# A change to a kernel

A Trainium2 kernel in Tile. Each change is traced through the code before it is run; then its result is given, and at the end why.

## The inputs

From the reference program:

~~~python
D_MODEL = 1024
BATCH = 1
SEQ = 1024
DEPTH = 1
ML_H = 4
ML_HD = D_MODEL // 8
ML_W = ML_H * ML_HD
ML_CONV = 4
ML_CHUNK = 64
ATT_H = 8
ATT_KV = 2
ATT_HD = 64
ATT_W = ATT_H * ATT_HD
WINDOW = 128
ATT_BLOCK = WINDOW
ROPE_THETA = 10000.0
MIX_W = ML_W + ATT_W
IN_COLS = 4 * ML_W + 2 * ML_H + ATT_W + 2 * ATT_KV * ATT_HD
D_FF = 2816
FFN_CONV = 3
N_MOD = 6
RMS_EPS = 1e-6
HEAD_DIM = 64
N_Q_HEADS = 8
N_KV_HEADS = 2
Q_PER_KV = N_Q_HEADS // N_KV_HEADS
ATTN_WIDTH = N_Q_HEADS * HEAD_DIM
KV_WIDTH = N_KV_HEADS * HEAD_DIM
ROPE_PAIRS = HEAD_DIM // 4
Q_BLOCK = 128
POOL_WINDOWS = (2, 4, 8, 16)
N_POOL_GROUPS = len(POOL_WINDOWS)
POOL_WIDTH = D_MODEL - ATTN_WIDTH
POOL_GROUP_DIM = POOL_WIDTH // N_POOL_GROUPS
MIX_WIDTH = ATTN_WIDTH + POOL_WIDTH
IN_WIDTH = ATTN_WIDTH + 2 * KV_WIDTH + POOL_WIDTH
D_FF_2 = ((8 * D_MODEL // 3 + 255) // 256) * 256
GRID_W = 64
EPS = 1e-6
_drawn_inputs = setup_inputs
def setup_inputs(seed=0):
    out = dict(first_inputs(seed))
    for name, value in second_inputs(seed + 1).items():
        if name != "x":
            out[name + "_2"] = value
    return out
def setup_inputs(seed=0):
    import zlib
    import numpy as np
    out = dict(_drawn_inputs(seed))
    spreads = {}
    factors = {'pre_mix_g': 3.751,
     'ml_conv_b': 8.0,
     'ml_i_b': 200.0,
     'ml_norm_g': 7.46,
     'attn_sinks': 8.0,
     'attn_norm_g': 4.042,
     'post_mix_g': 3.787,
     'pre_ffn_g': 2.773,
     'ffn_conv_b': 6.994,
     'post_ffn_g': 3.962,
     'norm1_g_2': 2.774,
     'q_norm_g_2': 8.0,
     'k_norm_g_2': 8.0,
     'pool_b_2': 6.442,
     'pool_scale_2': 3.127,
     'norm2_g_2': 7.709}
    for name, (base, spread) in spreads.items():
        noise = np.random.default_rng([zlib.crc32(name.encode()), seed]).standard_normal(out[name].shape)
        drawn = base * np.exp(spread * noise) if base else spread * noise
        out[name] = __import__('jax').numpy.asarray(drawn.astype(out[name].dtype))
    for name, factor in factors.items():
        out[name] = (out[name] * factor).astype(out[name].dtype)
    return out
~~~

## The kernel

This version passes the check below. Parts that the changes do not touch are left out, as marked.

~~~python
import math
from contextlib import ExitStack
import numpy as np
import concourse.bass as bass
import concourse.tile as tile
from concourse import mybir
F32 = mybir.dt.float32
F32R = mybir.dt.float32r
AF = mybir.ActivationFunctionType
ALU = mybir.AluOpType
AX = mybir.AxisListType
P = 128
D = 1024
S = 1024
NT = S // P
KD = D // P
FF = 2816
NP = FF // P
SLOT = 1056
NU, NW, NR = 17, 11, 3
EPS = 1e-6
NEG = -1e30
PRM = {"mlw": (0, 32), "mlb": (32, 8), "ffw": (40, 132), "ffb": (172, 44), "ang": (216, 4), "plb": (220, 4), "pls": (224, 4), "c": (228, 8), "gb": (236, 2)}
NPRM = 238
CST = {}
# ... lines 26 to 29 left out
NCST = _o
WINDOWS = (2, 4, 8, 16)
class Net:
    def __init__(self, tc, io):
        self.tc, self.nc, self.io = tc, tc.nc, io
        self.ctx = ExitStack()
        e = self.ctx.enter_context
        self.cp = e(tc.tile_pool(name="cp", bufs=1))
        self.hp = e(tc.tile_pool(name="hp", bufs=4))
        self.up = e(tc.tile_pool(name="up", bufs=NU))
        self.sp = e(tc.tile_pool(name="sp", bufs=4))
        self.ps = None
        self.dp = e(tc.tile_pool(name="dp", bufs=1, space=bass.MemoryType.DRAM))
        self.n_hi = 0
        self.uid = 0
    def nm(self, s):
        self.uid += 1
        return f"{s}_{self.uid}"
    def U(self, dt=F32, name="u"):
        return self.up.tile([P, SLOT], dt, tag="U", name=self.nm(name))
    def W(self, dt=F32, name="w"):
        return self.up.tile([P, SLOT], dt, tag="W", name=self.nm(name), bufs=NW)
    def R(self, name="r"):
        return self.up.tile([P, SLOT], F32, tag="R", name=self.nm(name), bufs=NR)
    def H(self, dt=F32R):
        return self.hp.tile([P, KD, 512], dt, tag="H", name=self.nm("h"))
    def Dps(self):
        return self.ps.tile([P, 1024], F32, tag="D", name=self.nm("d"), bufs=self.banks[0])
    def Mps(self):
        return self.ps.tile([P, 512], F32, tag="M", name=self.nm("m"), bufs=self.banks[1])
    def Fps(self):
        return self.ps.tile([P, 512], F32, tag="F", name=self.nm("f"), bufs=self.banks[2])
    def Sps(self):
        return self.ps.tile([P, 512], F32, tag="S", name=self.nm("s"), bufs=self.banks[3])
    def psum(self, d, m, f, s=0):
        if self.ps is not None:
            self.ps_ctx.close()
        self.ps_ctx = ExitStack()
        self.banks = (d, m, f, s)
        self.ps = self.ps_ctx.enter_context(self.tc.tile_pool(name=self.nm("ps"), bufs=1, space=bass.MemoryType.PSUM, reuse_waits="tile"))
    def small(self, n, name="s"):
        return self.sp.tile([P, n], F32, tag=f"s{n}", name=self.nm(name), bufs=12 if n <= 4 else 4)
    def split(self, hi, lo, src, eng=None):
        nc = self.nc
        if eng is None:
            eng = "act" if self.n_hi % 2 else "pool"
            self.n_hi += 1
        if eng == "act":
            nc.scalar.activation(hi, src, AF.Copy)
        elif eng == "dve":
            nc.vector.tensor_copy(hi, src)
        else:
            nc.gpsimd.tensor_scalar(hi, src, 1.0, 0.0, op0=ALU.mult, op1=ALU.add)
        nc.vector.tensor_tensor(lo, src, hi.bitcast(F32), op=ALU.subtract)
    def mm3(self, out, a, b, start, stop):
        nc = self.nc
        nc.tensor.matmul(out, a[0], b[0], start=start, stop=False)
        nc.tensor.matmul(out, a[0], b[1], start=False, stop=False)
        nc.tensor.matmul(out, a[1], b[0], start=False, stop=stop)
    def weights(self, items):
        self.w_items, self.w_raw, self.w_split, self.w_at = items, [], [], 0
    def w_load(self, upto):
        while len(self.w_raw) < min(upto, len(self.w_items)):
            ap = self.w_items[len(self.w_raw)]
            t = self.R("raw")
            self.nc.sync.dma_start(out=t[:, 0:ap.shape[1]], in_=ap)
            self.w_raw.append(t[:, 0:ap.shape[1]])
    def w_prep(self, upto):
        self.w_load(upto)
        while len(self.w_split) < min(upto, len(self.w_items)) and len(self.w_split) not in self.w_H:
            raw = self.w_raw[len(self.w_split)]
            n = raw.shape[1]
            hi, lo = self.W(F32R, "hi"), self.W(F32R, "lo")
            self.split(hi[:, 0:n], lo[:, 0:n], raw)
            self.w_split.append((hi[:, 0:n], lo[:, 0:n]))
    def w_next(self, ahead, raw_ahead=2):
        i = self.w_at
        self.w_at += 1
        self.w_prep(i + 1 + ahead)
        self.w_load(i + 1 + ahead + raw_ahead)
        return self.w_split[i]
    def rstd(self, ss, n, scale=1.0 / D, eps=EPS):
        r = self.small(n, "rstd")
        self.nc.gpsimd.tensor_scalar(r, ss, scale, eps, op0=ALU.mult, op1=ALU.add)
        self.nc.gpsimd.tensor_tensor(r, r, self.neghalf[:, 0:n], op=ALU.pow)
        return r
    def sumsq(self, src):
        ss = self.small(1, "ss")
        self.nc.scalar.activation(self.junk, src, AF.Square, accum_out=ss)
        return ss
    def to_hT(self, h, hT, n):
        nc = self.nc
        half, o = n // 4, (n % 4) * P
        hi, lo = hT[0][half], hT[1][half]
        for b in range(2):
            pt = self.Mps()
            for k in range(4):
                nc.tensor.transpose(pt[:, k * P:(k + 1) * P], h[:, (4 * b + k) * P:(4 * b + k + 1) * P], self.ident)
            ptv = pt.rearrange("p (k t) -> p k t", k=4)
            a, c = hi[:, 4 * b:4 * b + 4, o:o + P], lo[:, 4 * b:4 * b + 4, o:o + P]
            nc.scalar.activation(a, ptv, AF.Copy)
            nc.vector.tensor_tensor(c, ptv, a.bitcast(F32), op=ALU.subtract)
    def new_hT(self):
        hT = ([None, None], [None, None])
        return hT
    def hT_alloc(self, hT, half):
        hT[0][half] = self.H()
        hT[1][half] = self.H()
    def st(self, hT, n, k):
        o = (n % 4) * P
        return hT[0][n // 4][:, k, o:o + P], hT[1][n // 4][:, k, o:o + P]
    def mv(self, hT, half, k):
        return hT[0][half][:, k, :], hT[1][half][:, k, :]
    def form_a(self, hT, w):
        d = self.Dps()
        for half in range(2):
            for k in range(KD):
                ws = tuple(x[:, k * P:(k + 1) * P] for x in w)
                self.mm3(d[:, half * 512:(half + 1) * 512], ws, self.mv(hT, half, k), k == 0, k == KD - 1)
        return d
    def form_b(self, out, hT, n, w, per):
        N = out.shape[1]
        for k in range(KD):
            t, j = w[k // per], k % per
            self.mm3(out, self.st(hT, n, k), tuple(x[:, j * N:(j + 1) * N] for x in t), k == 0, k == KD - 1)
    def bvec(self, ap, n=1024, slot=None):
        t = (slot or self.U)(name="bv")
        self.nc.sync.dma_start(out=t[:, 0:n], in_=ap.partition_broadcast(P))
        return t[:, 0:n]
    def mod_acc(self, j):
        nc = self.nc
        acc = self.U(name="acc")[:, 0:1024]
        nc.gpsimd.memset(acc, 0.0)
        nc.sync.dma_start(out=acc[0:1], in_=self.io["b_ada"][j * D:(j + 1) * D].unsqueeze(0))
        return acc
    def mod_k(self, acc, j, k, slot):
        w = slot(name="ada")[:, 0:1024]
        self.nc.sync.dma_start(out=w, in_=self.io["w_ada"][k * P:(k + 1) * P, j * D:(j + 1) * D])
        self.nc.vector.scalar_tensor_tensor(acc, w, self.cact[:, k:k + 1], acc, op0=ALU.mult, op1=ALU.add)
# ... lines 169 to 184 left out
    def mod_steps(self):
        nc = self.nc
        for j, g, one in ((2, "post_mix_g", False), (4, "pre_ffn_g", True), (3, None, False), (5, "post_ffn_g", False)):
# ... lines 188 to 198 left out
            for half in range(2):
# ... lines 200 to 202 left out
                elif one:
                    nc.vector.scalar_tensor_tensor(a, p, 1.0, a, op0=ALU.add, op1=ALU.mult)
                else:
                    nc.vector.tensor_tensor(a, p, a, op=ALU.mult)
            nc.sync.dma_start(out=self.modr[j:j + 1, :], in_=acc[0:1])
            yield
    def step(self, gen, n=1):
        for _ in range(n):
            next(gen, None)
    def mod_row(self, j, slot=None):
        return self.bvec(self.modr[j, :], slot=slot)
    def weights_in_H(self):
        hi, lo = self.H(), self.H()
        out = []
        for i in range(4):
            self.w_load(self.w_at + 3)
            raw = self.w_raw[self.w_at]
            self.w_split.append(None)
            self.w_at += 1
            a, b = (x[:, 2 * i:2 * i + 2, :].rearrange("p a b -> p (a b)") for x in (hi, lo))
            self.split(a, b, raw)
            out.append((a, b))
        return out
    def run(self):
        nc, tc, io = self.nc, self.tc, self.io
        cst = self.cp.tile([P, NCST], F32, name="cst")
        prm = self.cp.tile([P, NPRM], F32, name="prm")
# ... lines 230 to 232 left out
        C = lambda n: cst[:, CST[n][0]:CST[n][0] + CST[n][1]]
        R = lambda n: prm[:, PRM[n][0]:PRM[n][0] + PRM[n][1]]
        self.C, self.prm_of = C, R
        self.ident, self.ones = C("ident"), C("ones")
        self.neghalf = self.cp.tile([P, 16], F32, name="neghalf")
        nc.gpsimd.memset(self.neghalf, -0.5)
        self.junk = self.cp.tile([P, 1024], mybir.dt.bfloat16, name="junk")
        self.modr = self.dp.tile([6, D], F32, name="modr")
        self.vmd = self.dp.tile([NT, P, 512], F32, name="vmd")
        self.ogd = self.dp.tile([NT, P, 512], F32, name="ogd")
        self.oad = self.dp.tile([NT, P, 512], F32, name="oad")
        self.x1d = self.dp.tile([S, D], F32, name="x1d")
        self.x2d = self.dp.tile([S, D], F32, name="x2d")
        self.x3d = self.dp.tile([S, D], F32, name="x3d")
# ... lines 247 to 255 left out
        order += [("d", NP - 2), ("d", NP - 1)]
        pick = lambda up, dn: [io[up][i] if a == "u" else io[dn][i * P:(i + 1) * P, :] for a, i in order]
        items += pick("w_up", "w_down")
        items += [io["w_u_2"][i] for i in range(4)] + [io["w_kv_2"][i] for i in range(2)]
# ... lines 260 to 272 left out
    def start(self):
        nc, io = self.nc, self.io
        c = self.prm_of("c")
        self.cact = self.cp.tile([P, 8], F32, name="cact")
        nc.scalar.activation(self.cact, c, AF.Tanh, scale=0.5)
        nc.vector.scalar_tensor_tensor(self.cact, self.cact, 1.0, c, op0=ALU.add, op1=ALU.mult)
        nc.vector.tensor_scalar(self.cact, self.cact, 0.5, None, op0=ALU.mult)
        xs, rs = [], []
        def load_x(n):
            x = self.U(name="x")
            nc.sync.dma_start(out=x[:, 0:1024], in_=io["x"][n * P:(n + 1) * P, :])
            xs.append(x[:, 0:1024])
            rs.append(self.rstd(self.sumsq(xs[n]), 1))
        load_x(0)
        Gs = self.bvec(io["pre_mix_g"])
# ... lines 288 to 295 left out
        def norm(n):
            if n % 4 == 0:
                self.hT_alloc(hT, n // 4)
            nc.vector.scalar_tensor_tensor(xs[n], xs[n], rs[n], Gs, op0=ALU.mult, op1=ALU.mult)
            if n:
                nc.gpsimd.tensor_tensor(xs[n], xs[n], sh, op=ALU.add)
            else:
                nc.vector.tensor_tensor(xs[n], xs[n], shp, op=ALU.add)
                nc.scalar.activation(sh, shp, AF.Copy)
            self.to_hT(xs[n], hT, n)
# ... lines 306 to 320 left out
    def mixer1(self, hT):
        nc, io, C, R = self.nc, self.io, self.C, self.prm_of
# ... lines 323 to 326 left out
        sinkb = self.cp.tile([P, 8], F32, name="sinkb")
        nc.sync.dma_start(out=sinkb, in_=io["attn_sinks"].partition_broadcast(P))
        nsink = self.cp.tile([P, 8], F32, name="nsink")
        nc.vector.tensor_scalar(nsink, sinkb, -1.0, None, op0=ALU.mult)
        mkr = self.cp.tile([P, 640], F32R, name="mkr")
        nc.vector.tensor_copy(mkr[:, 0:128], self.ident)
# ... lines 333 to 336 left out
        def rope1(a, b, src, n):
            G = src.shape[1]
            s4 = src.rearrange("p g (e d) -> p g e d", e=2)
            a4 = a.rearrange("p g (e d) -> p g e d", e=2)
            b4 = b.rearrange("p g (e d) -> p g e d", e=2)
            nc.vector.tensor_tensor(a4, s4, cos1[:, n, :].unsqueeze(1).unsqueeze(1).broadcast_to([P, G, 2, 32]), op=ALU.mult)
            nc.vector.tensor_tensor(b4[:, :, 0, :], s4[:, :, 1, :], nsin1[:, n, :].unsqueeze(1).broadcast_to([P, G, 32]), op=ALU.mult)
            nc.vector.tensor_tensor(b4[:, :, 1, :], s4[:, :, 0, :], sin1[:, n, :].unsqueeze(1).broadcast_to([P, G, 32]), op=ALU.mult)
            nc.gpsimd.tensor_tensor(a, a, b, op=ALU.add)
        wkv = [self.w_next(1) for _ in range(2)]
        kT = [self.U(F32R, "kT")[:, 0:1024] for _ in range(4)]
        vs = [self.U(F32R, "vs")[:, 0:1024].rearrange("p (n g e d) -> p n g e d", n=4, g=2, e=2) for _ in range(2)]
        for n in range(NT):
            kp = self.Fps()[:, 0:264]
            self.form_b(kp, hT, n, wkv, 4)
            t = self.U(name="kr")
            a, b = (t[:, i * 128:i * 128 + 128].rearrange("p (g d) -> p g d", g=2) for i in range(2))
            rope1(a, b, kp[:, 0:128].rearrange("p (g d) -> p g d", g=2), n)
            v = vs[n // 4][:, n % 4]
            kv = kp[:, 128:256].rearrange("p (g d) -> p g d", g=2)
            nc.scalar.activation(v[:, :, 0, :], kv, AF.Copy)
            nc.vector.tensor_tensor(v[:, :, 1, :], kv, v[:, :, 0, :].bitcast(F32), op=ALU.subtract)
            nc.scalar.copy(gt[:, :, 4 * n:4 * n + 4], kp[:, 256:264].rearrange("p (e h) -> p e h", e=2))
            self.k_stack(a, kT, n)
            self.step(self.mods, 2 if n < 2 else 1)
        self.psum(0, 3, 2, 3)
        wq = [self.w_next(0) for _ in range(4)]
        rat = self.cp.tile([P, 8], F32, name="rat")
        oT = {}
        def q_proj(n):
            qp = self.Fps()
            self.form_b(qp, hT, n, wq, 2)
            t = self.U(name="qr")
            a, b = (t[:, i * 512:i * 512 + 512].rearrange("p (g d) -> p g d", g=8) for i in range(2))
            rope1(a, b, qp.rearrange("p (g d) -> p g d", g=8), n)
            return self.q_stack(a)
        def scores(n, g, qT):
            lo = max(n - 1, 0)
            mk = maskr[1 if n else 0]
            p4 = self.U(name="p4")[:, 0:1024].rearrange("p (h k) -> p h k", h=4)
            mx, den, es = self.small(4, "mx"), self.small(4, "den"), self.small(4, "es")
            hs = slice(4 * g, 4 * g + 4)
            for pr in range(2):
                sp = self.Sps().rearrange("p (i k) -> p i k", i=2)
                for j in range(2):
                    i = 2 * pr + j
                    nc.tensor.matmul(sp[:, j], identr, mk, start=True, stop=False)
                    for e in range(2):
                        nc.tensor.matmul(sp[:, j], qT[:, 4 * g + i, :], kT[2 * g + e][:, lo * P:lo * P + 256], start=False, stop=(e == 1))
                mp = mx[:, 2 * pr:2 * pr + 2]
                nc.vector.reduce_max(mp, sp, axis=AX.X)
                nc.vector.scalar_tensor_tensor(mp, mp, -0.125, nsink[:, 4 * g + 2 * pr:4 * g + 2 * pr + 2], op0=ALU.mult, op1=ALU.min)
                for j in range(2):
                    i = 2 * pr + j
                    nc.scalar.activation(p4[:, i], sp[:, j], AF.Exp, bias=mx[:, i:i + 1], scale=0.125, accum_out=den[:, i:i + 1])
            nc.vector.tensor_tensor(es, sinkb[:, hs], mx, op=ALU.add)
            nc.scalar.activation(es, es, AF.Exp)
            nc.vector.tensor_tensor(den, den, es, op=ALU.add)
            nc.vector.reciprocal(den, den)
            nc.gpsimd.tensor_tensor(p4, p4, den.unsqueeze(2).broadcast_to([P, 4, 256]), op=ALU.mult)
            return p4
        def values(n, g, p4):
# ... lines 399 to 417 left out
            if g == 1:
# ... lines 419 to 424 left out
                nc.gpsimd.tensor_tensor(o, o, R("ang").unsqueeze(2).broadcast_to([P, 4, P]), op=ALU.mult)
                nc.sync.dma_start(out=self.oad[n], in_=oT.pop(n)[:, 0:512])
        jobs = [(n, g) for n in range(NT) for g in range(2)]
        qT, p4s = {}, {}
        done = [0, 0]
        def tick():
            if done[0] < len(jobs):
                n, g = jobs[done[0]]
                p4s[n, g] = scores(n, g, qT[n])
                done[0] += 1
            if done[1] + 2 < done[0] or (done[0] == len(jobs) and done[1] < len(jobs)):
                values(*jobs[done[1]], p4s.pop(jobs[done[1]]))
                done[1] += 1
        gates = self.gates(gt)
        qT[0] = q_proj(0)
        for n in range(NT):
            if n + 1 < NT:
                qT[n + 1] = q_proj(n + 1)
            tick()
            tick()
        hg = self.bvec(io["ml_norm_g"], 512)
        nc.vector.tensor_scalar(hg, hg, 0.5, None, op0=ALU.mult)
        def o_proj(n, w):
            op = self.Fps()
            self.form_b(op, hT, n, w, 2)
            og = self.U(name="og")[:, 0:512]
            nc.scalar.activation(og, op, AF.Tanh, scale=0.5)
            nc.vector.scalar_tensor_tensor(og, og, 1.0, hg, op0=ALU.add, op1=ALU.mult)
            nc.sync.dma_start(out=self.ogd[n], in_=og)
# ... lines 454 to 457 left out
        while done[1] < len(jobs):
            tick()
        rat = self.rstd(rat, 8, 1.0 / 512)
        self.psum(2, 2, 2)
        wh = self.cp.tile([P, 40], F32, name="wh")
        nc.vector.tensor_scalar(wh, self.prm[:, 0:40], 0.5, None, op0=ALU.mult)
        taps = wh[:, 0:32].rearrange("p (m j) -> p m j", j=4)
        QK = {}
        for m in range(8):
            w = self.w_next(1)
            d = self.form_a(hT, w)
            z = self.U(name="z")[:, 0:1024]
            nc.scalar.activation(z, d, AF.Identity, bias=wh[:, 32 + m:33 + m], scale=taps[:, m, 3:4])
            for j in range(1, 4):
                nc.vector.scalar_tensor_tensor(z[:, j:1024], d[:, 0:1024 - j], taps[:, m, 3 - j:4 - j], z[:, j:1024], op0=ALU.mult, op1=ALU.add)
# ... lines 473 to 477 left out
            for i in range(4):
# ... lines 479 to 481 left out
                if m < 4:
                    nc.gpsimd.tensor_scalar(t, t, 1.0 / math.sqrt(128.0), 0.0, op0=ALU.mult, op1=ALU.add)
            self.step(self.mods, 2 if m < 2 else 1)
        q_of = lambda h, c: QK[0, c // 2][:, h, (c % 2) * P:(c % 2) * P + P]
        k_of = lambda h, c: QK[1, c // 2][:, h, (c % 2) * P:(c % 2) * P + P]
        wo = [self.w_next(0) for _ in range(4)]
        h2T = self.new_hT()
        ys, hos, ml, state, st = {}, {}, {}, {}, [None]
        def at_part(n):
            oa = self.R("oa")[:, 0:512]
# ... lines 492 to 496 left out
            for half in range(2):
                hs = slice(half * 512, half * 512 + 512)
                ps = self.Fps()
                for j in range(4):
                    self.mm3(ps, (ao[:, 0, j], ao[:, 1, j]), tuple(x[:, hs] for x in wat[j]), j == 0, j == 3)
                nc.scalar.activation(y[:, hs], ps, AF.Copy, scale=rat[:, n:n + 1])
        def ml_prep(n):
            hn = ml.pop(n)
            m = self.Mps()
            for h in range(4):
                nc.tensor.transpose(m[:, h * P:(h + 1) * P], hn[:, h * P:(h + 1) * P], self.ident)
            ho = hos[n] = self.U(F32R, "ho")[:, 0:1024].rearrange("p (e j t) -> p e j t", e=2, j=4)
            mv = m.rearrange("p (j t) -> p j t", j=4)
            nc.scalar.activation(ho[:, 0], mv, AF.Copy)
            nc.vector.tensor_tensor(ho[:, 1], mv, ho[:, 0].bitcast(F32), op=ALU.subtract)
        def ml_part(n):
            ho, y = hos.pop(n), ys[n]
            xr = self.W(name="xr")[:, 0:1024]
            nc.sync.dma_start(out=xr, in_=io["x"][n * P:(n + 1) * P, :])
            for half in range(2):
# ... lines 517 to 520 left out
                nc.vector.tensor_tensor(y[:, hs], y[:, hs], ps, op=ALU.add)
            r = self.rstd(self.sumsq(y), 1)
            nc.vector.scalar_tensor_tensor(y, y, r, G1, op0=ALU.mult, op1=ALU.mult)
            nc.vector.tensor_tensor(xr, xr, y, op=ALU.add)
            nc.sync.dma_start(out=self.x1d[n * P:(n + 1) * P, :], in_=xr)
            r = self.rstd(self.sumsq(xr), 1)
            nc.vector.scalar_tensor_tensor(y, xr, r, Gs2, op0=ALU.mult, op1=ALU.mult)
            nc.gpsimd.tensor_tensor(y, y, sh2, op=ALU.add)
        def tr(n):
            if n % 4 == 0:
                self.hT_alloc(h2T, n // 4)
            self.to_hT(ys.pop(n), h2T, n)
        for t in range(NT + 3):
            if t >= 3:
# ... lines 535 to 539 left out
            if 1 <= t <= NT:
                ml[t - 1] = self.ml_mid(t - 1, gates, q_of, state.pop(t - 1), st)
            if t == 2:
                o_proj(6, wo)
                o_proj(7, wo)
                wat, wml = self.weights_in_H(), self.weights_in_H()
                G1, Gs2, sh2 = (self.mod_row(j, self.W) for j in (2, 4, 3))
                at_part(0)
            if t >= 3:
                if t - 2 < NT:
                    at_part(t - 2)
                ml_part(t - 3)
            if t == NT + 2:
                for n in range(4):
                    tr(n)
        for n in range(4, NT):
            tr(n)
        return h2T
    def k_stack(self, a, kT, n):
        nc = self.nc
        ks = self.U(F32R, "ks")[:, 0:512].rearrange("p (g e r d) -> p g e r d", g=2, e=2, r=2)
        ab = a.unsqueeze(2).broadcast_to([P, 2, 2, 64])
        nc.scalar.activation(ks[:, :, 0], ab, AF.Copy)
        nc.vector.tensor_tensor(ks[:, :, 1], ab, ks[:, :, 0].bitcast(F32), op=ALU.subtract)
        m = self.Mps()
        for i in range(4):
            nc.tensor.transpose(m[:, i * P:(i + 1) * P], ks[:, i // 2, i % 2].rearrange("p r d -> p (r d)").bitcast(F32), self.ident)
        for i in range(4):
            nc.scalar.activation(kT[i][:, n * P:(n + 1) * P], m[:, i * P:(i + 1) * P], AF.Copy)
    def q_stack(self, a, slot=None):
        nc = self.nc
        qs = self.U(F32R, "qs")[:, 0:1024].rearrange("p (g e d) -> p g e d", g=8, e=2)
        nc.scalar.activation(qs[:, :, 0], a, AF.Copy)
        nc.vector.tensor_tensor(qs[:, :, 1], a, qs[:, :, 0].bitcast(F32), op=ALU.subtract)
        qT = (slot or self.U)(F32R, "qT")[:, 0:1024]
        for b in range(2):
            m = self.Mps()
            for i in range(4):
                nc.tensor.transpose(m[:, i * P:(i + 1) * P], qs[:, 4 * b + i].rearrange("p e d -> p (e d)").bitcast(F32), self.ident)
            nc.scalar.activation(qT[:, b * 512:b * 512 + 512], m, AF.Copy)
        return qT.rearrange("p (h t) -> p h t", h=8)
    def o_sum(self, out, ov):
        nc = self.nc
        o4 = ov.rearrange("p (j e t) -> p j e t", j=2, e=2)
        tmp = self.sp.tile([P, 256], F32, tag="C", name=self.nm("otmp"), bufs=2).rearrange("p (j t) -> p j t", j=2)
        nc.scalar.copy(tmp[0:64], o4[64:128, :, 0])
        nc.scalar.copy(tmp[64:128], o4[0:64, :, 1])
        nc.vector.tensor_tensor(out[0:64], o4[0:64, :, 0], tmp[0:64], op=ALU.add)
        nc.vector.tensor_tensor(out[64:128], o4[64:128, :, 1], tmp[64:128], op=ALU.add)
    def gates(self, gt):
        nc, ident = self.nc, self.ident
        K = 32
        u = self.U(name="gates")[0:K]
        B, M, W1, f, t, b = (u[:, i * P:(i + 1) * P] for i in range(6))
        p, row, m2, rs, dd = (u[:, i:i + n] for i, n in ((768, 1), (776, 40), (816, 1), (824, 64), (896, K)))
        A = self.cp.tile([K, P], F32, name="gateA")
        gb = self.prm_of("gb")[0:K]
        m = self.Mps()
        for i in range(2):
            nc.tensor.transpose(m[0:K, i * P:(i + 1) * P], gt[:, i], ident)
        nc.vector.tensor_scalar(B, m[0:K, 0:P], gb[:, 0:1], None, op0=ALU.add)
        nc.vector.tensor_scalar(f, m[0:K, P:2 * P], gb[:, 1:2], None, op0=ALU.add)
        nc.vector.scalar_tensor_tensor(t, f, -1.0, f, op0=ALU.mult, op1=ALU.min)
        nc.scalar.activation(t, t, AF.Exp)
# ... lines 604 to 620 left out
        nc.vector.tensor_scalar(A, M, p, -1.0, op0=ALU.max, op1=ALU.mult)
        nc.vector.tensor_scalar(W1, A, p, None, op0=ALU.add)
        nc.vector.tensor_scalar(M, B, A[:, P - 1:P], None, op0=ALU.add)
        nc.vector.tensor_tensor(t, A, b, op=ALU.subtract)
        nc.scalar.activation(m2, W1[:, P - 1:P], AF.Exp)
        nc.vector.tensor_scalar(dd, ident[0:K, 0:K], m2, None, op0=ALU.mult)
        d = self.Mps()
        nc.tensor.matmul(d[:, 4 * K:5 * K], self.ones[0:K], dd, start=True, stop=True)
        for i, x in enumerate((B, W1, M, t)):
            nc.tensor.transpose(d[:, i * K:(i + 1) * K], x, ident[0:K, 0:K])
        col = self.cp.tile([P, 5 * K], F32, name="col")
# ... lines 632 to 635 left out
    def ml_front(self, c, gates, q_of, k_of):
        nc, C = self.nc, self.C
        A, col = gates
        w1, w2, vo = self.U(name="w1"), None, self.U(name="vo")
        W = w1[:, 0:512].rearrange("p (h t) -> p h t", h=4)
        v = vo[:, 0:516].rearrange("p (h c) -> p h c", h=4)
# ... lines 642 to 664 left out
    def ml_mid(self, c, gates, q_of, tiles, st):
# ... lines 666 to 668 left out
        W = w1[:, 0:512].rearrange("p (h t) -> p h t", h=4)
        num = w1[:, 512:1028].rearrange("p (h c) -> p h c", h=4)
        v = vo[:, 0:516].rearrange("p (h c) -> p h c", h=4)
        if c < NT - 1:
# ... lines 673 to 677 left out
            new = self.sp.tile([P, 516], F32, tag="C", name=self.nm("C"), bufs=2).rearrange("p (h c) -> p h c", h=4)
            if c == 0:
                nc.scalar.activation(new, u[:, :, 0:129], AF.Copy)
            else:
                for h in range(4):
                    nc.vector.scalar_tensor_tensor(new[:, h], st[0][:, h], col(4, c)[:, h:h + 1], u[:, h, 0:129], op0=ALU.mult, op1=ALU.add)
        if c > 0:
# ... lines 685 to 687 left out
            for h in range(4):
                nc.scalar.activation(num[:, h], e[:, h, 0:129], AF.Copy, scale=col(1, c)[:, h:h + 1])
        d = self.Dps().rearrange("p (h c) -> p h c", h=4)
        for h in range(4):
            nc.tensor.matmul(d[:, h, 0:129], W[:, h], v[:, h], start=True, stop=True)
        if c == 0:
            nc.scalar.activation(num, d[:, :, 0:129], AF.Copy)
        else:
            nc.vector.tensor_tensor(num, num, d[:, :, 0:129], op=ALU.add)
        if c < NT - 1:
            st[0] = new
        r, ss, t = self.small(4, "r"), self.small(4, "ss4"), self.small(4, "t4")
        nc.vector.scalar_tensor_tensor(r, num[:, :, 128], -1.0, num[:, :, 128], op0=ALU.mult, op1=ALU.max)
        nc.vector.tensor_tensor(r, r, col(3, c), op=ALU.max)
        nc.vector.reciprocal(r, r)
        for h in range(4):
            nc.scalar.activation(self.junk[:, 0:128], num[:, h, 0:128], AF.Square, scale=r[:, h:h + 1], accum_out=ss[:, h:h + 1])
        rs = self.rstd(ss, 4, 1.0 / 128)
        nc.vector.tensor_tensor(t, r, rs, op=ALU.mult)
        hn = w1[:, 0:512]
# ... lines 708 to 710 left out
    def ffn1(self, h2T):
        nc, io, R = self.nc, self.io, self.prm_of
        ffw = R("ffw").rearrange("p (m j) -> p m j", j=3)
        ffb = R("ffb")
        y = [None] * NT
        def up(m):
            d = self.form_a(h2T, self.w_next(2))
            z = self.U(name="z")[:, 0:1024]
            nc.scalar.activation(z, d, AF.Identity, bias=ffb[:, m:m + 1], scale=ffw[:, m, 2:3])
            for j in (1, 2):
                nc.vector.scalar_tensor_tensor(z[:, j:1024], d[:, 0:1024 - j], ffw[:, m, 2 - j:3 - j], z[:, j:1024], op0=ALU.mult, op1=ALU.add)
            return z
        def pair(p):
            g = up(p)
            nc.scalar.activation(g, g, AF.Gelu_apprx_tanh)
            v = up(NP + p)
            nc.vector.tensor_tensor(g, g, v, op=ALU.mult)
            return self.hidden(g)
        def down(hid, first, last):
            w = [self.w_next(1) for _ in hid]
            for n in range(NT):
                if first:
                    y[n] = self.U(name="y")[:, 0:1024]
                self.down_tile(y[n], hid, w, n, first)
                if last:
                    last(n)
        hids = []
        for p in range(NP):
            hids.append(pair(p))
            if p >= 2 and p % 2 == 0:
                down(hids[:2], p == 2, None)
                hids = hids[2:]
        G2 = self.mod_row(5, self.W)
        n1 = self.bvec(io["norm1_g_2"], slot=self.W)
        h3T = self.new_hT()
        def chain(n):
            r = self.rstd(self.sumsq(y[n]), 1)
            xr = self.U(name="xr")[:, 0:1024]
            nc.sync.dma_start(out=xr, in_=self.x1d[n * P:(n + 1) * P, :])
            nc.vector.scalar_tensor_tensor(y[n], y[n], r, G2, op0=ALU.mult, op1=ALU.mult)
            nc.gpsimd.tensor_tensor(xr, xr, y[n], op=ALU.add)
            nc.sync.dma_start(out=self.x2d[n * P:(n + 1) * P, :], in_=xr)
            r = self.rstd(self.sumsq(xr), 1)
            nc.vector.scalar_tensor_tensor(y[n], xr, r, n1, op0=ALU.mult, op1=ALU.mult)
            if n >= 1:
                tr(n - 1)
            if n == NT - 1:
                tr(n)
        def tr(n):
            if n % 4 == 0:
                self.hT_alloc(h3T, n // 4)
            self.to_hT(y[n], h3T, n)
        down(hids, False, chain)
        return h3T
    def hidden(self, g):
        hi, lo = self.U(F32R, "hh")[:, 0:1024], self.U(F32R, "hl")[:, 0:1024]
        self.split(hi, lo, g)
        return hi, lo
    def down_tile(self, y, hid, w, n, first):
        nc = self.nc
        ts = slice(n * P, n * P + P)
        for half in range(2):
            hs = slice(half * 512, half * 512 + 512)
            ps = self.Fps()
            for j in range(len(hid)):
                self.mm3(ps, tuple(x[:, ts] for x in hid[j]), tuple(x[:, hs] for x in w[j]), j == 0, j == len(hid) - 1)
            if first:
                nc.scalar.activation(y[:, hs], ps, AF.Copy)
            else:
                nc.vector.tensor_tensor(y[:, hs], y[:, hs], ps, op=ALU.add)
    def mixer2(self, h3T):
        nc, io, C, R = self.nc, self.io, self.C, self.prm_of
        tab = self.U(name="rope2")[:, 0:1024]
        nc.sync.dma_start(out=tab, in_=io["rope2"])
        cos2 = tab[:, 0:512].rearrange("p (n d) -> p n d", n=NT)
        sin2, nsin2 = (tab[:, i:i + 256].rearrange("p (n a d) -> p n a d", n=NT, a=2) for i in (512, 768))
        gq, gk = (self.cp.tile([P, 64], F32, name=f"g{i}") for i in "qk")
        nc.sync.dma_start(out=gq, in_=io["q_norm_g_2"].partition_broadcast(P))
        nc.sync.dma_start(out=gk, in_=io["k_norm_g_2"].partition_broadcast(P))
        def normed(src, G, g, n, scale, eps):
            t = self.U(name="qn")
            a, b = (t[:, i * 512:i * 512 + G * 64] for i in range(2))
            a3, b3 = (x.rearrange("p (g d) -> p g d", g=G) for x in (a, b))
            nc.scalar.activation(a, src, AF.Copy)
            nc.scalar.activation(b, a, AF.Square)
            ss = self.small(G, "ssq")
            nc.vector.reduce_sum(ss, b3, axis=AX.X)
            r = self.rstd(ss, G, scale, eps)
            nc.vector.tensor_tensor(a3, a3, r.unsqueeze(2).broadcast_to([P, G, 64]), op=ALU.mult)
            nc.gpsimd.tensor_tensor(a3, a3, g.unsqueeze(1).broadcast_to([P, G, 64]), op=ALU.mult)
            a5 = a.rearrange("p (g a e d) -> p g a e d", g=G, a=2, e=2)
            b5 = b.rearrange("p (g a e d) -> p g a e d", g=G, a=2, e=2)
            bc = lambda x: x[:, n].unsqueeze(1).broadcast_to([P, G, 2, 16])
            nc.vector.tensor_tensor(b5[:, :, :, 0], a5[:, :, :, 1], bc(nsin2), op=ALU.mult)
            nc.vector.tensor_tensor(b5[:, :, :, 1], a5[:, :, :, 0], bc(sin2), op=ALU.mult)
            nc.vector.tensor_tensor(a3, a3, cos2[:, n].unsqueeze(1).broadcast_to([P, G, 64]), op=ALU.mult)
            nc.vector.tensor_tensor(a, a, b, op=ALU.add)
            return a3
        edge = C("edge")
        groups = (3, 2, 1, 0)
        us = {g: self.U(name="u")[:, 0:1040] for g in groups}
        wu = [self.w_next(0) for _ in groups]
        for g in groups:
            nc.gpsimd.memset(us[g][:, 0:8], 0.0)
            nc.gpsimd.memset(us[g][:, 1032:1040], 0.0)
        pT = [None] * 4
        def u_half(i, half):
            m = self.Fps()
            for k in range(KD):
                self.mm3(m, tuple(x[:, k * P:(k + 1) * P] for x in wu[i]), self.mv(h3T, half, k), k == 0, k == KD - 1)
            nc.scalar.activation(us[groups[i]][:, 8 + half * 512:520 + half * 512], m, AF.Copy)
        def window(g):
            w, u = WINDOWS[g], us[g]
            eng = nc.gpsimd if g >= 2 else nc.vector
            s, step = u, 1
            f = self.U(name="f")[:, 0:1040]
            while step < w:
                L = 1040 - 2 * step + 1
# ... lines 829 to 839 left out
        def pooled(g, pl):
            pw = self.sp.tile([P, 128], F32, tag="C", name=self.nm("pw"), bufs=2)
            nc.sync.dma_start(out=pw, in_=io["pool_w_2"][g])
            d = self.Dps()
            for half in range(2):
                hs = slice(half * 512, half * 512 + 512)
                nc.tensor.matmul(d[:, hs], pw, pl[:, hs], start=True, stop=True)
            nc.vector.tensor_scalar(pl, d, R("plb")[:, g:g + 1], R("pls")[:, g:g + 1], op0=ALU.add, op1=ALU.mult)
            pT[g] = self.hidden(pl)
        for i in range(4):
            u_half(i, 0)
        wkv = None
        pls = {}
        for i in range(4):
            u_half(i, 1)
            pls[groups[i]] = window(groups[i])
            if i:
                pooled(groups[i - 1], pls.pop(groups[i - 1]))
        wkv = [self.w_next(1) for _ in range(2)]
        kT = [self.U(F32R, "kT")[:, 0:1024] for _ in range(4)]
        vs = [self.U(F32R, "vs")[:, 0:1024].rearrange("p (n g e d) -> p n g e d", n=4, g=2, e=2) for _ in range(2)]
        for n in range(NT):
            kp = self.Fps()[:, 0:256]
            self.form_b(kp, h3T, n, wkv, 4)
            v = vs[n // 4][:, n % 4]
            kv = kp[:, 128:256].rearrange("p (g d) -> p g d", g=2)
            nc.scalar.activation(v[:, :, 0, :], kv, AF.Copy)
            nc.vector.tensor_tensor(v[:, :, 1, :], kv, v[:, :, 0, :].bitcast(F32), op=ALU.subtract)
            a = normed(kp[:, 0:128], 2, gk, n, 1.0 / 64, EPS)
            self.k_stack(a, kT, n)
            if n == 0:
                pooled(0, pls.pop(0))
        wp = [self.w_next(0) for _ in range(4)]
        for n in range(NT):
            xr = self.U(name="x2")[:, 0:1024]
            nc.sync.dma_start(out=xr, in_=self.x2d[n * P:(n + 1) * P, :])
            self.down_tile(xr, pT, wp, n, False)
            nc.sync.dma_start(out=self.x3d[n * P:(n + 1) * P, :], in_=xr)
        wq = [self.w_next(0) for _ in range(4)]
        qT, prs, pts, aos = {}, {}, {}, []
        def q_proj(n):
            qp = self.Fps()
            self.form_b(qp, h3T, n, wq, 2)
            qT[n] = self.q_stack(normed(qp, 8, gq, n, 1.0, 64.0 * EPS), self.W if n < 3 else self.U)
        def scores(n, g, i):
            d = self.Dps()
            for half in range(2):
                for e in range(2):
                    nc.tensor.matmul(d[:, half * 512:half * 512 + 512], qT[n][:, 4 * g + i], kT[2 * g + e][:, half * 512:half * 512 + 512],
                                     start=(e == 0), stop=(e == 1))
            nmx, den = self.small(1, "nmx"), self.small(1, "den1")
            nc.vector.reduce_max(nmx, d, axis=AX.X, negate=True)
            pr = self.U(name="pr")[:, 0:1024]
            nc.scalar.activation(pr, d, AF.Exp, bias=nmx, accum_out=den)
            nc.vector.reciprocal(den, den)
            nc.gpsimd.tensor_scalar(pr, pr, den, 0.0, op0=ALU.mult, op1=ALU.add)
            return pr
        def turn(pr, pt, i):
            for b in range(2):
                m = self.Mps()
                for k in range(4):
                    nc.tensor.transpose(m[:, k * P:(k + 1) * P], pr[:, (4 * b + k) * P:(4 * b + k + 1) * P], self.ident)
                mv = m.rearrange("p (k t) -> p k t", k=4)
                a, c = (x[:, 4 * b:4 * b + 4, i * P:(i + 1) * P] for x in pt)
                nc.scalar.activation(a, mv, AF.Copy)
                nc.vector.tensor_tensor(c, mv, a.bitcast(F32), op=ALU.subtract)
        def pv(n, g, pt):
            if g == 0:
                aos.append(self.U(F32R, "ao")[:, 0:1024].rearrange("p (e j t) -> p e j t", e=2, j=4))
            ao = aos[n]
            ov = self.Fps()
            for kt in range(8):
                vk = vs[kt // 4][:, kt % 4, g].rearrange("p e d -> p (e d)")
                for e in range(2):
                    nc.tensor.matmul(ov, vk, pt[e][:, kt, :], start=(kt == 0 and e == 0), stop=(kt == 7 and e == 1))
            ot = self.sp.tile([P, 256], F32, tag="C", name=self.nm("ot"), bufs=2).rearrange("p (j t) -> p j t", j=2)
            self.o_sum(ot, ov)
            self.split(ao[:, 0, 2 * g:2 * g + 2], ao[:, 1, 2 * g:2 * g + 2], ot, "act")
        jobs = [(n, g, i) for n in range(NT) for g in range(2) for i in range(4)]
        LAG = 2
        for n in range(NT):
            q_proj(n)
        wa = [self.w_next(0) for _ in range(4)]
        for t in range(len(jobs) + LAG + 1):
            if t < len(jobs):
                prs[t] = scores(*jobs[t])
            if LAG <= t < len(jobs) + LAG:
                n, g, i = jobs[t - LAG]
                if i == 0:
                    pts[n, g] = (self.H(), self.H())
                turn(prs.pop(t - LAG), pts[n, g], i)
            if t > LAG and jobs[t - LAG - 1][2] == 3:
                n, g, _ = jobs[t - LAG - 1]
                pv(n, g, pts.pop((n, g)))
        n2 = self.bvec(io["norm2_g_2"], slot=self.R)
        h4T = self.new_hT()
        x3, h4 = [], {}
        def tr(n):
            if n % 4 == 0:
                self.hT_alloc(h4T, n // 4)
            self.to_hT(h4.pop(n), h4T, n)
        for n in range(NT):
            xr = self.U(name="x3")[:, 0:1024]
            x3.append(xr)
            nc.sync.dma_start(out=xr, in_=self.x3d[n * P:(n + 1) * P, :])
            ao = aos[n]
            for half in range(2):
                hs = slice(half * 512, half * 512 + 512)
# ... lines 948 to 950 left out
                nc.vector.tensor_tensor(xr[:, hs], xr[:, hs], ps, op=ALU.add)
            r = self.rstd(self.sumsq(xr), 1)
            t = h4[n] = self.U(name="h4")[:, 0:1024]
            nc.vector.scalar_tensor_tensor(t, xr, r, n2, op0=ALU.mult, op1=ALU.mult)
            if n:
                tr(n - 1)
        tr(NT - 1)
        return h4T, x3
    def ffn2(self, h4T, x3):
        nc, io = self.nc, self.io
        def pair(p):
            d = self.form_a(h4T, self.w_next(2))
            z = self.U(name="z")[:, 0:1024]
            nc.scalar.activation(z, d, AF.Silu)
            d = self.form_a(h4T, self.w_next(2))
            nc.vector.tensor_tensor(z, z, d, op=ALU.mult)
            return self.hidden(z)
        def down(hid, last):
            w = [self.w_next(1) for _ in hid]
            for n in range(NT):
                self.down_tile(x3[n], hid, w, n, False)
                if last:
                    nc.sync.dma_start(out=io["out"][n * P:(n + 1) * P, :], in_=x3[n])
# ... lines 974 to 980 left out
def _cols(w, m):
    k = w.shape[0] // P
    return np.ascontiguousarray(w.reshape(k, P, m, P).transpose(2, 1, 0, 3).reshape(m, P, k * P))
def _ks(w, per):
    k, n = w.shape[0] // P, w.shape[1]
    return np.ascontiguousarray(w.reshape(k // per, per, P, n).transpose(0, 2, 1, 3).reshape(k // per, P, per * n))
def _feat(v):
    return v.reshape(-1, P).T
def _rope(pos, half):
    inv = np.float32(10000.0) ** (-np.arange(half, dtype=np.float32) / np.float32(half))
    ang = (pos.astype(np.float32)[:, None] * inv[None, :].astype(np.float32)).astype(np.float32)
    return np.cos(ang), np.sin(ang)
def _tok(t):
    return t.reshape(NT, P, -1).transpose(1, 0, 2).reshape(P, -1)
def _constants():
    i, j = np.arange(P)[:, None], np.arange(256)[None, :]
    c = {
        "ident": np.eye(P), "ones": np.ones((P, P)),
# ... lines 999 to 1007 left out
    c["edge"] = np.broadcast_to(e.reshape(1, 64), (P, 64))
    masks = np.concatenate([np.where(j <= i, 0.0, NEG), np.where((j <= i + P) & (j > i), 0.0, NEG)], axis=1).astype(np.float32)
    cst = np.concatenate([c[n] for n in CST], axis=1).astype(np.float32)
    pos = np.arange(S)
    co, si = _rope(pos, 32)
    rope1 = np.concatenate([_tok(co), _tok(si), _tok(-si)], axis=1)
    (cr, sr), (cc, sc) = _rope(pos // 64, 16), _rope(pos % 64, 16)
    s = np.concatenate([sr, sc], axis=1)
    rope2 = np.concatenate([_tok(np.concatenate([cr, cr, cc, cc], axis=1)), _tok(s), _tok(-s)], axis=1)
    return cst, masks, rope1.astype(np.float32), rope2.astype(np.float32)
def _arrays(inputs):
    a = {n: np.asarray(v) for n, v in inputs.items()}
    a = {n: (v if n in ("x", "c") else v[0]) for n, v in a.items()}
    w = a["w_in"]
    w2 = a["w_in_2"]
    up = a["w_up"].reshape(D, 2, NP, P).transpose(0, 2, 1, 3).reshape(D, 2 * FF)
    gu = np.stack([a["w_gate_2"].reshape(D, NP, P), a["w_up_2"].reshape(D, NP, P)], axis=2).reshape(D, 2 * FF)
    cst, masks, rope1, rope2 = _constants()
    prm = np.concatenate([
# ... lines 1027 to 1029 left out
        np.stack([np.tile(a[n], P // 4) for n in ("ml_i_b", "ml_f_b")], axis=1)], axis=1)
    u = _cols(w2[:, 768:1280], 4)[::-1]
    out = {
        "x": a["x"][0], "w_ada": a["w_ada"], "b_ada": a["b_ada"], "cst": cst, "masks": masks, "rope1": rope1, "rope2": rope2, "prm": prm,
        "w_kvg": _ks(np.concatenate([w[:, 2568:2824], w[:, 2048:2056]], axis=1), 4), "w_q": _ks(w[:, 2056:2568], 2),
        "w_v": _ks(w[:, 1024:1536], 2), "w_o": _ks(w[:, 1536:2048], 2), "w_qk": _cols(w[:, 0:1024], 8),
        "w_out": a["w_out"], "w_up": _cols(up, 44), "w_down": a["w_down"],
# ... lines 1037 to 1044 left out
def build(tc, io):
    Net(tc, io).run()
def kernel(**inputs):
    import concourse.bacc as bacc
    from concourse.bass_utils import run_bass_kernel_spmd
    nc = bacc.Bacc("TRN2", target_bir_lowering=False, num_devices=1)
    arrays = _arrays(inputs)
    io = {n: nc.dram_tensor(n, v.shape, mybir.dt.from_np(v.dtype), kind="ExternalInput").ap() for n, v in arrays.items()}
    io["out"] = nc.dram_tensor("out", (S, D), F32, kind="ExternalOutput").ap()
    with tile.TileContext(nc) as tc:
        build(tc, io)
    r = run_bass_kernel_spmd(nc, [arrays], core_ids=[0])
    return r.results[0]["out"].reshape(1, S, D)
~~~

## The check

Each version is built for the chip and then run in the instruction-level simulator with its race detector on. The run must end, and the outputs must be finite and agree with the reference within bounds. A version can fail by a data race, a semaphore race, a deadlock, NaN or inf, wrong values, a read of memory that it has not written, or a refusal by the build. The simulator fills memory that was never written with NaN and refuses most reads of bytes that still belong to an earlier tile. Tile gives a tile its slot at its first write; tiles of one tag take their slots in the order in which the code first writes them, while other ready work may be reordered; a deadlock over slots is found when the kernel is built. The race detector takes semaphore waits and drains, with what follows from them, as order. Queue order serves between TensorE's matmuls and transposes, except in the row-tile case below; on another engine it does not order a compute instruction's write after an earlier compute instruction's read, whatever the distance. It also counts as data races, when nothing orders them, two engines on one PSUM bank and 32-partition quadrant, reads included; two matmuls from different row tiles of one tiling mode into one bank and quadrant; and two Pool instructions in which different Q7 cores both read or both write the same 16 partitions, the cores being counted from each operand's start partition. A wait on an engine's compute instruction covers its earlier compute instructions. Most reads of SBUF or PSUM bytes last written under another tensor's name are refused, padding included.

## Change 1, to the kernel above

~~~diff
--- before.py
+++ after.py
@@ -369,7 +369,7 @@
             t = self.U(name="qr")
             a, b = (t[:, i * 512:i * 512 + 512].rearrange("p (g d) -> p g d", g=8) for i in range(2))
             rope1(a, b, qp.rearrange("p (g d) -> p g d", g=8), n)
-            return self.q_stack(a)
+            return self.q_turn(self.q_split(a))
         def scores(n, g, qT):
             lo = max(n - 1, 0)
             mk = maskr[1 if n else 0]
@@ -566,11 +566,14 @@
             nc.tensor.transpose(m[:, i * P:(i + 1) * P], ks[:, i // 2, i % 2].rearrange("p r d -> p (r d)").bitcast(F32), self.ident)
         for i in range(4):
             nc.scalar.activation(kT[i][:, n * P:(n + 1) * P], m[:, i * P:(i + 1) * P], AF.Copy)
-    def q_stack(self, a, slot=None):
+    def q_split(self, a):
         nc = self.nc
         qs = self.U(F32R, "qs")[:, 0:1024].rearrange("p (g e d) -> p g e d", g=8, e=2)
         nc.scalar.activation(qs[:, :, 0], a, AF.Copy)
         nc.vector.tensor_tensor(qs[:, :, 1], a, qs[:, :, 0].bitcast(F32), op=ALU.subtract)
+        return qs
+    def q_turn(self, qs, slot=None):
+        nc = self.nc
         qT = (slot or self.U)(F32R, "qT")[:, 0:1024]
         for b in range(2):
             m = self.Mps()
@@ -787,15 +790,17 @@
         gq, gk = (self.cp.tile([P, 64], F32, name=f"g{i}") for i in "qk")
         nc.sync.dma_start(out=gq, in_=io["q_norm_g_2"].partition_broadcast(P))
         nc.sync.dma_start(out=gk, in_=io["k_norm_g_2"].partition_broadcast(P))
-        def normed(src, G, g, n, scale, eps):
+        def norm_a(src, G, scale, eps):
             t = self.U(name="qn")
             a, b = (t[:, i * 512:i * 512 + G * 64] for i in range(2))
-            a3, b3 = (x.rearrange("p (g d) -> p g d", g=G) for x in (a, b))
             nc.scalar.activation(a, src, AF.Copy)
             nc.scalar.activation(b, a, AF.Square)
             ss = self.small(G, "ssq")
-            nc.vector.reduce_sum(ss, b3, axis=AX.X)
-            r = self.rstd(ss, G, scale, eps)
+            nc.vector.reduce_sum(ss, b.rearrange("p (g d) -> p g d", g=G), axis=AX.X)
+            return a, b, self.rstd(ss, G, scale, eps)
+        def norm_b(abr, G, g, n):
+            a, b, r = abr
+            a3 = a.rearrange("p (g d) -> p g d", g=G)
             nc.vector.tensor_tensor(a3, a3, r.unsqueeze(2).broadcast_to([P, G, 64]), op=ALU.mult)
             nc.gpsimd.tensor_tensor(a3, a3, g.unsqueeze(1).broadcast_to([P, G, 64]), op=ALU.mult)
             a5 = a.rearrange("p (g a e d) -> p g a e d", g=G, a=2, e=2)
@@ -858,17 +863,21 @@
         wkv = [self.w_next(1) for _ in range(2)]
         kT = [self.U(F32R, "kT")[:, 0:1024] for _ in range(4)]
         vs = [self.U(F32R, "vs")[:, 0:1024].rearrange("p (n g e d) -> p n g e d", n=4, g=2, e=2) for _ in range(2)]
-        for n in range(NT):
+        ka = {}
+        def k_proj(n):
             kp = self.Fps()[:, 0:256]
             self.form_b(kp, h3T, n, wkv, 4)
+            ka[n] = norm_a(kp[:, 0:128], 2, 1.0 / 64, EPS)
             v = vs[n // 4][:, n % 4]
             kv = kp[:, 128:256].rearrange("p (g d) -> p g d", g=2)
             nc.scalar.activation(v[:, :, 0, :], kv, AF.Copy)
             nc.vector.tensor_tensor(v[:, :, 1, :], kv, v[:, :, 0, :].bitcast(F32), op=ALU.subtract)
-            a = normed(kp[:, 0:128], 2, gk, n, 1.0 / 64, EPS)
-            self.k_stack(a, kT, n)
-            if n == 0:
-                pooled(0, pls.pop(0))
+        k_proj(0)
+        pooled(0, pls.pop(0))
+        for n in range(NT):
+            if n + 1 < NT:
+                k_proj(n + 1)
+            self.k_stack(norm_b(ka.pop(n), 2, gk, n), kT, n)
         wp = [self.w_next(0) for _ in range(4)]
         for n in range(NT):
             xr = self.U(name="x2")[:, 0:1024]
@@ -876,11 +885,13 @@
             self.down_tile(xr, pT, wp, n, False)
             nc.sync.dma_start(out=self.x3d[n * P:(n + 1) * P, :], in_=xr)
         wq = [self.w_next(0) for _ in range(4)]
-        qT, prs, pts, aos = {}, {}, {}, []
+        qT, qa, prs, pts, aos = {}, {}, {}, {}, []
         def q_proj(n):
             qp = self.Fps()
             self.form_b(qp, h3T, n, wq, 2)
-            qT[n] = self.q_stack(normed(qp, 8, gq, n, 1.0, 64.0 * EPS), self.W if n < 3 else self.U)
+            qa[n] = norm_a(qp, 8, 1.0, 64.0 * EPS)
+        def q_turn(n):
+            qT[n] = self.q_turn(qa.pop(n), self.W if n < 3 else self.U)
         def scores(n, g, i):
             d = self.Dps()
             for half in range(2):
@@ -917,8 +928,13 @@
             self.split(ao[:, 0, 2 * g:2 * g + 2], ao[:, 1, 2 * g:2 * g + 2], ot, "act")
         jobs = [(n, g, i) for n in range(NT) for g in range(2) for i in range(4)]
         LAG = 2
-        for n in range(NT):
-            q_proj(n)
+        for n in range(NT + 2):
+            if n < NT:
+                q_proj(n)
+            if 1 <= n <= NT:
+                qa[n - 1] = self.q_split(norm_b(qa[n - 1], 8, gq, n - 1))
+            if n >= 2:
+                q_turn(n - 2)
         wa = [self.w_next(0) for _ in range(4)]
         for t in range(len(jobs) + LAG + 1):
             if t < len(jobs):
~~~

### Trace

1. The diff, in order.
 - mixer1 `q_proj`: `q_stack(a)` becomes `q_turn(q_split(a))`. Tag U tiles qs and qT, tag M PSUM.
 - `q_stack` is cut into `q_split` (writes qs) and `q_turn` (transposes, writes qT).
 - `normed` is cut into `norm_a` (qn tile, sum of squares, rstd) and `norm_b` (scaling, rope), with tags U, s2 and s8.
 - K loop of mixer2: `k_proj(n + 1)` now comes before `norm_b` and `k_stack` of n. `pooled(0, ...)` moves between `k_proj(0)` and the loop. Tags U, F, M, D, s2, C.
 - Q phase of mixer2: a three-stage pipeline with `q_proj(n)`, split of n-1, turn of n-2. Tags U, W, F, M, s8.

2. mixer1. `q_split` writes both halves of qs, then `q_turn` allocates qT and transposes. The instructions and first writes stand in the old order: qr, qs, qT. Nothing calls `q_stack` any more in the printed lines: mixer1 uses the new pair and mixer2 uses its local `q_turn` around `self.q_turn`. The local name does not shadow the method. Closed by `return self.q_turn(self.q_split(a))`.

3. `norm_a` and `norm_b` data. `a`, `b` and `r` are returned. `norm_b` makes a3 again from `a`, and b5 from `b`; both inner writes of b5 cover e = 0 and e = 1, so every column of `b` is rewritten before `nc.vector.tensor_tensor(a, a, b, op=ALU.add)`. It ends with `return a3`, the shape that `k_stack` and `q_split` take. `norm_b` uses tab, gq and gk, which were loaded at the top. The Pool operands are all SBUF tiles; the read of `src` in PSUM stays on ScalarE. Values are unchanged.

4. Small tiles. For K, ss and r are both tag s2 with 12 buffers. Per n two are taken, and r(n) lives past ss(n+1) and r(n+1): three or four live at most, so 12 suffice. For Q, tag s8 has 4 buffers: with r(n-1) live, ss(n) and r(n) follow, which makes three. Fits.

5. Tag U in the K loop, with `NU` = 17. Which tiles live through the loop?
 - tab: `norm_b` reads cos2, sin2 and nsin2 for K and later for Q. 1 slot.
 - pT: `self.hidden(pl)` gives two U tiles per group, read after the loop by `self.down_tile(xr, pT, wp, n, False)`. With four groups, 8 slots.
 - kT: 4 slots, read by `scores`.
 - vs: 2 slots, read by `pv`. vs[0] is first written at n = 0, vs[1] at n = 4 (`vs[n // 4]`).
 So 14 slots are lasting before n = 4 and 15 from then on. The us, f and pl tiles are done once pooled(0) has run. The lines left out of `window` can only add to the tiles before that point; this count does not need them.

6. The old loop against that count: at n = 4 the 15 lasting tiles, one qn and one ks make 17. The next qn waits for the release of an earlier one, whose readers have all their slots. It fitted exactly, which agrees with the passing version.

7. The new loop, first trip. `k_proj(0)` first-writes qn0, then vs[0]. `pooled(0)` first-writes the last two pT tiles; pl is held until `split` has read it. Lasting then: tab, 8 pT, vs[0] = 10, and qn0 makes 11. `k_proj(1)` gives qn1: 12. `k_stack(0)` gives ks0: 13, then kT[0] to kT[3]: 17 at most. All get slots, and qn0 and ks0 are released after the transposes and the ks writes.

8. Trips n = 1 and n = 2: 14 lasting, qn(n), qn(n+1), ks(n): 17. ks(n) can be written, then qn(n) goes free, and the transposes free ks(n). The loop moves on with no slot to spare.

9. Trip n = 3: `k_proj(4)` runs first. Held before it: 14 lasting plus qn3 = 15. `norm_a` first-writes qn4: 16. Then `nc.scalar.activation(v[:, :, 0, :], kv, AF.Copy)` first-writes vs[1]: 17. Next in tag order is ks3, written by `nc.scalar.activation(ks[:, :, 0], ab, AF.Copy)`. It needs an 18th slot. Can any of the 17 be released first?
 - qn3: `ab` is a view of its `a`, and both writes of ks3 read it. It is released only after ks3 has its slot.
 - qn4: read by `norm_b(4)` and by the writes of ks4, which stands behind ks3 in the tag.
 - kT and vs: their readers `scores` and `pv` come much later and write U tiles (pr, ao) behind ks3.
 - tab: read by every later `norm_b`, up to the Q phase.
 - pT: its matmuls add into xr tiles named "x2", U tiles first written after ks3, and the eight passes all read pT. None can finish.
 No release is possible, so ks3 waits for qn3 and qn3 waits for ks3.

10. Would another order of ready work avoid it? First writes of one tag keep the code's order, so qn4 and vs[1] precede ks3. Even if ks3 had gone ahead of vs[1], trip n = 4 holds 15 lasting tiles, qn4 and qn5, and ks4 asks for number 18. Tags W and R are separate slots, so they lend none. The cycle does not depend on the schedule.

11. PSUM in the K loop. kp(n+1) is tag F and its readers are `norm_a` and the v writes, all within `k_proj`, so nothing of kp is carried over a trip. `k_stack` uses Mps and releases it with the kT copies. No bank is held across the pipeline stages.

12. The Q phase, for completeness. pT is free by then, so lasting tiles are tab, 4 kT and 2 vs = 7. At loop n = 7, just before turn 5 ends, there are qT3, qT4, qT5, qn7, qn6, qs6 and qs5: 14 in all. It fits. qT0 to qT2 go to W beside the 8 tiles of wq, 11 of `NW` = 11, as before. `qa[n - 1]` is replaced by qs before `qa.pop(n)` reads it two trips after `q_proj`, and at n = 8 and n = 9 the guards leave only the split of 7 and the turns of 6 and 7. All eight qT are made.

13. Weighing. Data flow, operand legality, PSUM and the Q pipeline stand. The K pipeline keeps a second qn tile alive while ks needs its slot, in a tag that was full to the last slot. The circular wait over tag U is certain, and it would be found at the build, before any value is computed. The forecast is a deadlock over slots.

Verdict before the run: it deadlocks (chance of passing: 3 in 100).

### Result

The version deadlocked.

~~~text
DeadlockException: Deadlock detected!
Tile raw_1546_10431 (needed by I-10432, InstDMACopy from kernel.py::95) is waiting for a slot of tag 'R' of pool 'up' (bufs=3); all of that tag's slots are held by raw_1513_10165, raw_1516_10171, raw_1519_10177.
Tile lo_1518_10174 (needed by I-10176, InstTensorTensor from kernel.py::83) is waiting for a slot of tag 'W' of pool 'up' (bufs=11); all of that tag's slots are held by hi_1444_9703, hi_1446_9707, hi_1450_9715, hi_1511_10161, hi_1514_10167, hi_1517_10173, lo_1445_9704, lo_1447_9708, lo_1451_9716, lo_1512_10162, lo_1515_10168.
Tile ks_1489_9972 (needed by I-9973, InstActivation from kernel.py::562) is waiting for a slot of tag 'U' of pool 'up' (bufs=17); all of that tag's slots are held by hh_1424_9606, hh_1433_9653, hh_1442_9699, hh_1465_9768, hl_1425_9607, hl_1434_9654, hl_1443_9700, hl_1466_9769, kT_1453_9721, kT_1454_9722, kT_1455_9723, kT_1456_9724, qn_1480_9903, qn_1486_9956, rope2_1394_9383, vs_1457_9725, vs_1458_9726.
Tile f_1503_10090 (needed by I-10091, InstMatmult from kernel.py::86) is waiting for a slot of tag 'F' of pool 'ps_478' (bufs=2); all of that tag's slots are held by f_1491_9984, f_1497_10037.
If the tiles on a line above must be live at the same time, raise bufs= for their tag or give some of them another tag.
  line 1070, in kernel: with tile.TileContext(nc) as tc:
~~~

## Trying a fix

Step 9 found this fault: its qn3, qn4 and ks3 are qn_1480, qn_1486 and waiting ks_1489; vs_1458, rope2_1394, eight hh/hl, four kT and vs_1457 complete the 17. The overlapping K `qn` tiles need slots outside tag U, and W has room during that loop.

~~~diff
--- before.py
+++ after.py
@@ -791,6 +791,6 @@
         nc.sync.dma_start(out=gq, in_=io["q_norm_g_2"].partition_broadcast(P))
         nc.sync.dma_start(out=gk, in_=io["k_norm_g_2"].partition_broadcast(P))
-        def norm_a(src, G, scale, eps):
-            t = self.U(name="qn")
+        def norm_a(src, G, scale, eps, slot=None):
+            t = (slot or self.U)(name="qn")
             a, b = (t[:, i * 512:i * 512 + G * 64] for i in range(2))
             nc.scalar.activation(a, src, AF.Copy)
@@ -868,5 +868,5 @@
             kp = self.Fps()[:, 0:256]
             self.form_b(kp, h3T, n, wkv, 4)
-            ka[n] = norm_a(kp[:, 0:128], 2, 1.0 / 64, EPS)
+            ka[n] = norm_a(kp[:, 0:128], 2, 1.0 / 64, EPS, self.W)
             v = vs[n // 4][:, n % 4]
             kv = kp[:, 128:256].rearrange("p (g d) -> p g d", g=2)
~~~

In the K loop tag U then holds 15 lasting tiles and at most two ks, 17 in all, so each ks gets a slot. Tag W holds six weight tiles, four for wkv and two for the first wp, plus at most two qn: 8 of 11. The remaining wp tiles come later in tag order and wait for tiles that can finish. The Q phase keeps its count of 14. The main risk is a second fault hidden by the deadlock. Chance of passing: 91 in 100.

The patched version passed the check.

The pass confirms that moving the K `qn` tiles to tag W removes the cycle and that no second fault hid behind it; the patched version was not run on a chip. For the check the patch cures the fault and keeps both pipelines. It uses W slots that weight tiles could use. Another place to mend is ks, through a slot argument of `k_stack`; that was not tried. The pass does not measure the forecast's peak counts. "At most two qn" holds in code order only: the qn and ks tiles now have different tags, so a later qn may be written into a free W slot before an earlier ks is. Each qn is still released once its own ks has been written, and no ks waits for a W slot.

## Why change 1 failed

The rule stands under "The check": a tile takes its slot at its first write, and first writes of one tag keep code order. A tile whose own writes read a held tile therefore cannot wait for that tile's slot. Before the change the K loop held one qn and one ks beside the 15 lasting tiles, exactly 17, and finished each n before the next projection, so a slot always came free.

On a chip. The build stops while the instructions are being ordered, so no program exists and nothing reaches a chip.

The trace in hindsight. The forecast was right, and step 9 decided it. Step 10 holds too: another order of vs[1] and ks3 would only have moved the stop to the next trip. Step 5 put aside the left-out lines of `window`, and the message lists no tile of theirs among the holders of tag U. The first result settles the slot count. The Q pipeline of step 12 was not tested by that build, which stopped at the slots; the patched version keeps it unchanged and passes.

To carry over. When a software pipeline issues the next trip's projection before this trip's consumer, recount the shared tag at every trip, above all where a lasting tile is first written, and check whether the tile asking for a slot is itself needed to release one of the holders.
